# A change to a kernel

A Trainium2 kernel in Tile. Each change is traced through the code before it is run; then its result is given, and at the end why.

## The inputs

From the reference program:

~~~python
D_MODEL = 1024
BATCH = 1
SEQ = 1024
DEPTH = 2
N_A = max(1, DEPTH // 2)
N_B = DEPTH - N_A
D_CONV = D_MODEL
CONV_K = 3
N_HEADS = 16
HEAD_DIM = D_MODEL // N_HEADS
D_ATTN = N_HEADS * HEAD_DIM
Q_BLOCK = 128
EPS = 1e-6
kernel_name = "yoco_shortconv_stickbreaking_adaln"
_drawn_inputs = setup_inputs
def setup_inputs(seed: int = 0) -> dict:
    key = jax.random.key(seed)
    ks = jax.random.split(key, 20)
    D = D_MODEL
    nrm = lambda k, shape, s: jax.random.normal(k, shape, jnp.float32) * s
    return {
        "x": nrm(ks[0], (BATCH, SEQ, D), 1.0),
        "c": nrm(ks[1], (BATCH, D), 1.0),
        "a_mod_w": nrm(ks[2], (N_A, D, 3 * D), 0.02),
        "a_mod_b": nrm(ks[3], (N_A, 3 * D), 0.01),
        "a_norm_g": 1.0 + nrm(ks[4], (N_A, D), 0.02),
        "a_w_in": nrm(ks[5], (N_A, D, 4 * D_CONV), D ** -0.5),
        "a_conv_w": nrm(ks[6], (N_A, CONV_K, D_CONV), CONV_K ** -0.5),
        "a_w_out": nrm(ks[7], (N_A, D_CONV, D), D_CONV ** -0.5),
        "kv_mod_w": nrm(ks[8], (D, 2 * D), 0.02),
        "kv_mod_b": nrm(ks[9], (2 * D,), 0.01),
        "kv_norm_g": 1.0 + nrm(ks[10], (D,), 0.02),
        "w_kv": nrm(ks[11], (D, 2 * D_ATTN), D ** -0.5),
        "b_mod_w": nrm(ks[12], (N_B, D, 3 * D), 0.02),
        "b_mod_b": nrm(ks[13], (N_B, 3 * D), 0.01),
        "b_norm_g": 1.0 + nrm(ks[14], (N_B, D), 0.02),
        "b_w_qz": nrm(ks[15], (N_B, D, 2 * D_ATTN), D ** -0.5),
        "b_w_out": nrm(ks[16], (N_B, D_ATTN, D), D_ATTN ** -0.5),
        "final_norm_g": 1.0 + nrm(ks[17], (D,), 0.02),
    }
def setup_inputs(seed=0):
    import zlib
    import numpy as np
    out = dict(_drawn_inputs(seed))
    spreads = {}
    factors = {'a_mod_b': 3.91,
     'a_norm_g': 3.72,
     'kv_mod_b': 8.0,
     'kv_norm_g': 8.0,
     'b_mod_b': 8.0,
     'b_norm_g': 8.0,
     'final_norm_g': 2.885}
    for name, (base, spread) in spreads.items():
        noise = np.random.default_rng([zlib.crc32(name.encode()), seed]).standard_normal(out[name].shape)
        drawn = base * np.exp(spread * noise) if base else spread * noise
        out[name] = __import__('jax').numpy.asarray(drawn.astype(out[name].dtype))
    for name, factor in factors.items():
        out[name] = (out[name] * factor).astype(out[name].dtype)
    return out
~~~

## The kernel

This version passes the check below.

~~~python
import math
from contextlib import ExitStack
import concourse.bass as bass
import concourse.tile as tile
from concourse import mybir
from concourse._compat import with_exitstack
from concourse.masks import make_identity, make_upper_triangular
F32 = mybir.dt.float32
F32R = mybir.dt.float32r
AF = mybir.ActivationFunctionType
ALU = mybir.AluOpType
AX = mybir.AxisListType.X
P = 128
D = 1024
T = 1024
KT = D // P
HALF = 512
NH = T // HALF
DH = 64
NPAIR = 8
EPS = 1e-6
NSFX = 5
SPILL = NPAIR - 2
EARLY = 4
WARM = (6, 6, 3)
WARM_X = 8
REST = (0, 0, 4, 0, 0, 0, 0, 0)
CHUNKS = ((0, 512), (512, 768), (768, 1024))
C_C, C_AB, C_KVB, C_BB, C_AG, C_KVG, C_BG, C_FG, C_CW = 0, 8, 32, 48, 72, 80, 88, 96, 104
@with_exitstack
def decoder_kernel(ctx, tc, vecs, xT, a_mod, kv_mod, b_mod, w_in, w_out_a, w_kv, w_qz, w_out_b, outT):
    nc = tc.nc
    PSUM = bass.MemoryType.PSUM
    const = ctx.enter_context(tc.tile_pool(name="const", bufs=1))
    wpool = ctx.enter_context(tc.tile_pool(name="wpool", bufs=1))
    xk = ctx.enter_context(tc.tile_pool(name="xk", bufs=16))
    dram = ctx.enter_context(tc.tile_pool(name="dram", bufs=1, space=bass.MemoryType.DRAM))
    psum = ctx.enter_context(tc.tile_pool(name="psum", bufs=1, space=PSUM))
    PS_BUFS = {"mm": 2, "z": 2, "tr": 2, "o": 2}
    seq = [0]
    def ps_tile(tag):
        return psum.tile([P, HALF], F32, name=f"ps_{tag}", tag=tag, bufs=PS_BUFS[tag])
    def ps_any():
        tags = ("mm", "z", "tr")
        seq[0] += 1
        return ps_tile(tags[seq[0] % len(tags)])
    vec = const.tile([P, 128], F32, name="vec")
    nc.sync.dma_start(vec, vecs)
    ident = const.tile([P, P], F32, name="ident")
    make_identity(nc, ident)
    floor = const.tile([P, HALF + P], F32, name="floor")
    nc.gpsimd.memset(floor[:, :HALF], 0.0)
    make_upper_triangular(nc, floor[:, HALF:])
    minus = const.tile([P, 1], F32, name="minus")
    nc.gpsimd.memset(minus, -1.0)
    cs = const.tile([P, 8], F32, name="cs")
    nc.scalar.activation(cs, vec[:, C_C:C_C + 8], AF.Sigmoid)
    nc.vector.tensor_mul(cs, cs, vec[:, C_C:C_C + 8])
    one = const.tile([P, 1], F32, name="one")
    nc.gpsimd.memset(one, 1.0)
    x1_dram = dram.tile([KT, P, T], F32, name="x1_dram")
    og_dram = [dram.tile([NPAIR, P, T], F32, name=f"og_{part}") for part in ("hi", "lo")]
    def raw_tile():
        return wpool.tile([P, KT * P], F32, name="raw", tag="raw", bufs=3)
    def sum_groups(out, src):
        n = src.shape[1] // P
        for c0 in range(0, n, 4):
            w = min(4, n - c0)
            ps = ps_tile("o")
            for i in range(w):
                nc.tensor.transpose(ps[:, i * P:(i + 1) * P], src[:, (c0 + i) * P:(c0 + i + 1) * P], ident)
            nc.vector.tensor_reduce(out[:, c0:c0 + w], ps[:, :w * P].rearrange("p (n k) -> p n k", k=P), AX, ALU.add)
            yield slice(c0, c0 + w)
    def column_sums(out, src):
        for _ in sum_groups(out, src):
            pass
    def column_totals(terms, n):
        ps = ps_tile("o")[:, :n]
        for k, (src, factor) in enumerate(terms):
            for i in range(n):
                nc.tensor.matmul(ps[:, i:i + 1], lhsT=src[:, i * P:(i + 1) * P], rhs=factor,
                                 start=(k == 0 and i == 0), stop=(k == len(terms) - 1 and i == n - 1))
        return ps
    def gemv(w, part, stage=None):
        acc = tmp.tile([P, D], F32, name="gacc", tag="gacc", bufs=1)
        width = D if stage else HALF
        for kt in range(KT):
            for c0 in range(0, D, width):
                raw = stage() if stage else tmp.tile([P, HALF], F32, name="graw", tag="graw", bufs=3)
                nc.sync.dma_start(raw, w[kt * P:(kt + 1) * P, part * D + c0:part * D + c0 + width])
                sl = slice(c0, c0 + width)
                if kt == 0:
                    nc.vector.tensor_scalar(acc[:, sl], raw, cs[:, 0:1], None, op0=ALU.mult)
                else:
                    nc.vector.scalar_tensor_tensor(acc[:, sl], raw, cs[:, kt:kt + 1], acc[:, sl],
                                                   op0=ALU.mult, op1=ALU.add)
        return acc
    def warm(src, n):
        for _ in range(n):
            nc.tensor.matmul(ps_tile("z")[:, :P], lhsT=src[:, :P], rhs=src[:, :P], start=True, stop=True)
    def mod_vec(w, part, bias_col, name, stage=None, gain_col=None):
        acc = gemv(w, part, stage)
        s = const.tile([P, 8], F32, name="gsum", tag="gsum", bufs=2)
        v = const.tile([P, 8], F32, name=name)
        b0 = bias_col + 8 * part
        for c in sum_groups(s, acc):
            nc.vector.tensor_add(v[:, c], s[:, c], vec[:, b0 + c.start:b0 + c.stop])
            if gain_col is not None:
                nc.vector.scalar_tensor_tensor(v[:, c], v[:, c], 1.0, vec[:, gain_col + c.start:gain_col + c.stop],
                                               op0=ALU.add, op1=ALU.mult)
        return v
    def split(hi, lo, full, lo_eng):
        nc.scalar.activation(hi, full, AF.Copy)
        lo_eng.tensor_tensor(lo, full, hi.bitcast(F32), op=ALU.subtract)
    def load_weights(src, gain=None, hi_tag="whi", lo_tag="wlo", pool=None, bufs=2, stage=None, shift=None):
        raw = (stage or raw_tile)()
        nc.sync.dma_start(raw, src)
        hi = (pool or wpool).tile([P, KT * P], F32R, name="whi", tag=hi_tag, bufs=bufs)
        lo = (pool or wpool).tile([P, KT * P], F32R, name="wlo", tag=lo_tag, bufs=bufs)
        terms = raw if gain is None else scaled(raw, gain, shift)
        split(hi, lo, raw, nc.gpsimd)
        return terms, hi, lo
    def scaled(raw, gain, shift):
        terms = shift_terms(raw, shift)
        raw3 = raw.rearrange("p (k n) -> p k n", k=KT)
        nc.vector.tensor_tensor(raw3, raw3, gain.unsqueeze(2).broadcast_to([P, KT, P]), op=ALU.mult)
        return terms
    def shift_terms(raw, shift):
        acc = const.tile([P, P], F32, name="bacc", tag="bacc", bufs=3)
        nc.vector.tensor_scalar(acc, raw[:, 0:P], shift[:, 0:1], None, op0=ALU.mult)
        for kt in range(1, KT):
            nc.vector.scalar_tensor_tensor(
                acc, raw[:, kt * P:(kt + 1) * P], shift[:, kt:kt + 1], acc, op0=ALU.mult, op1=ALU.add)
        return acc
    def shift_bias(acc, tag):
        bias = const.tile([P, 1], F32, name="bias", tag="bias", bufs=8)
        ps = ps_tile(tag)
        nc.tensor.transpose(ps[:, :P], acc, ident)
        nc.vector.tensor_reduce(bias, ps[:, :P], AX, ALU.add)
        return bias
    def linear(ps, w, ah, al, sl, kts=range(KT)):
        hi, lo = w
        for kt in kts:
            wh, wl = hi[:, kt * P:(kt + 1) * P], lo[:, kt * P:(kt + 1) * P]
            nc.tensor.matmul(ps, lhsT=wh, rhs=ah[kt][:, sl], start=(kt == kts[0]), stop=False)
            nc.tensor.matmul(ps, lhsT=wh, rhs=al[kt][:, sl], start=False, stop=False)
            nc.tensor.matmul(ps, lhsT=wl, rhs=ah[kt][:, sl], start=False, stop=(kt == kts[-1]))
    def rms_columns(ssq, lo_t=0, hi_t=T, more=None, total=None):
        n = (hi_t - lo_t) // P
        v = const.tile([P, 8], F32, name="rv", tag="rv", bufs=2)[:, :n]
        y = const.tile([P, 8], F32, name="ry", tag="ry", bufs=2)[:, :n]
        t = const.tile([P, 8], F32, name="rt", tag="rt", bufs=2)[:, :n]
        if total is not None:
            pass
        elif more is None:
            column_sums(v, ssq[:, lo_t:hi_t])
            total = v
        else:
            total = column_totals([(ssq[:, lo_t:hi_t], one), (more, one)], n)
        nc.vector.tensor_scalar(v, total, 1.0 / D, EPS, op0=ALU.mult, op1=ALU.add)
        I32 = mybir.dt.int32
        nc.vector.tensor_scalar(t.bitcast(I32), v.bitcast(I32), 1, None, op0=ALU.arith_shift_right)
        nc.vector.tensor_scalar(y.bitcast(I32), t.bitcast(I32), -1.0, float(0x5F3759DF), op0=ALU.mult, op1=ALU.add)
        for _ in range(3):
            nc.vector.tensor_mul(t, y, y)
            nc.vector.scalar_tensor_tensor(t, t, -0.5, v, op0=ALU.mult, op1=ALU.mult)
            nc.vector.scalar_tensor_tensor(y, t, 1.5, y, op0=ALU.add, op1=ALU.mult)
        return y
    def row_block(y, c0, w):
        pb = ps_tile("o")
        for i in range(w):
            nc.tensor.transpose(pb[:, i * P:(i + 1) * P], y[:, c0 + i:c0 + i + 1].broadcast_to([P, P]), ident)
        return pb[:, :w * P]
    def rms_rows(y, rbc, lo_t=0, hi_t=T):
        n = (hi_t - lo_t) // P
        for c0 in range(0, n, 4):
            w = min(4, n - c0)
            nc.vector.tensor_copy(rbc[:, lo_t + c0 * P:lo_t + (c0 + w) * P], row_block(y, c0, w))
    def rms_scale(ssq, rbc, lo_t=0, hi_t=T):
        rms_rows(rms_columns(ssq, lo_t, hi_t), rbc, lo_t, hi_t)
    def halves():
        return [slice(h * HALF, (h + 1) * HALF) for h in range(NH)]
    papw = ExitStack()
    yk = papw.enter_context(tc.tile_pool(name="yk", bufs=16))
    tmp = papw.enter_context(tc.tile_pool(name="tmpa", bufs=1))
    def stile():
        return tmp.tile([P, HALF], F32, name="s", tag="s", bufs=10)
    rbc_a = const.tile([P, T], F32, name="rbc", tag="rbc", bufs=1)
    def ytile():
        return xk.tile([P, T], F32, name="stage", tag="xk")
    M_B, M_C, M_U, M_Z = 0, 1, 2, 3
    def gain_half(c, out):
        acc = tmp.tile([P, HALF], F32, name="hacc", tag="graw", bufs=3)
        cols = slice(D + c * HALF, D + (c + 1) * HALF)
        for kt in range(0, KT, 2):
            raw = ytile()
            nc.sync.dma_start(raw.rearrange("p (k n) -> p k n", k=2),
                              a_mod[kt * P:(kt + 2) * P, cols].rearrange("(k p) n -> p k n", p=P))
            for k, sl in enumerate(halves()):
                if kt + k == 0:
                    nc.vector.tensor_scalar(acc, raw[:, sl], cs[:, 0:1], None, op0=ALU.mult)
                else:
                    nc.vector.scalar_tensor_tensor(acc, raw[:, sl], cs[:, kt + k:kt + k + 1], acc,
                                                   op0=ALU.mult, op1=ALU.add)
            if c == 0 and kt // 2 < len(WARM):
                warm(raw, WARM[kt // 2])
            if kt + 2 < KT:
                yield
        column_sums(out, acc)
        b0 = C_AB + KT + 4 * c
        nc.vector.tensor_add(out, out, vec[:, b0:b0 + 4])
        nc.vector.scalar_tensor_tensor(out, out, 1.0, vec[:, C_AG + 4 * c:C_AG + 4 * c + 4], op0=ALU.add, op1=ALU.mult)
        yield
    gain_a = [const.tile([P, 4], F32, name=f"gain_a{c}") for c in range(2)]
    for _ in gain_half(0, gain_a[0]):
        pass
    rest = gain_half(1, gain_a[1])
    first = {M_C: load_weights(w_in[M_C * KT], stage=ytile)}
    xh, xl = [], []
    ssq = ps_tile("o")[:, :KT]
    for kt in range(KT):
        xr = ytile()
        nc.sync.dma_start(xr, xT[kt * P:(kt + 1) * P, :])
        if kt == 0:
            warm(xr, WARM_X)
        h = yk.tile([P, T], F32R, name="xh", tag="yk")
        l = yk.tile([P, T], F32R, name="xl", tag="yk")
        for sl in halves() if kt < 2 else (slice(0, T),):
            g = gain_a[kt // 4][:, kt % 4:kt % 4 + 1]
            nc.scalar.activation(h[:, sl], xr[:, sl], AF.Copy, scale=g)
            nc.vector.scalar_tensor_tensor(l[:, sl], xr[:, sl], g, h[:, sl].bitcast(F32), op0=ALU.mult, op1=ALU.subtract)
        xh.append(h)
        xl.append(l)
        if kt == 0:
            first[M_U] = load_weights(w_in[M_U * KT], stage=ytile)
        nc.scalar.activation(xr, xr, AF.Square)
        with tc.high_priority():
            for i in range(KT):
                nc.tensor.matmul(ssq[:, i:i + 1], lhsT=xr[:, i * P:(i + 1) * P], rhs=one,
                                 start=(kt == 0 and i == 0), stop=(kt == KT - 1 and i == KT - 1))
        if kt == 3:
            raw_b = ytile()
            nc.sync.dma_start(raw_b, w_in[M_B * KT])
        for _ in range(REST[kt]):
            next(rest)
        if kt == 3:
            hi_b, lo_b = (tmp.tile([P, 2 + T], F32R, name="wb", tag="v", bufs=2)[:, :T] for _ in range(2))
            split(hi_b, lo_b, raw_b, nc.gpsimd)
            first[M_B] = raw_b, hi_b, lo_b
    def lin(w):
        out = []
        for sl in halves():
            ps = ps_any()
            linear(ps, w, xh, xl, sl)
            out.append(ps)
        return out
    for m in (M_C, M_U):
        pss = lin(first[m][1:])
        first[m] = first[m][0], [stile() for _ in pss]
        for s, ps in zip(first[m][1], pss):
            nc.scalar.activation(s, ps, AF.Copy)
    with tc.high_priority():
        y_a = rms_columns(None, total=ssq)
        shift_a = mod_vec(a_mod, 0, C_AB, "shift_a", ytile)
        rms_rows(y_a, rbc_a)
    first[M_B] = first[M_B][0], lin(first[M_B][1:])
    def modulated(x, gain, rms, shift, hi, lo):
        nc.vector.scalar_tensor_tensor(x, x, gain, rms, op0=ALU.mult, op1=ALU.mult)
        nc.scalar.activation(hi, x, AF.Identity, bias=shift)
        nc.vector.scalar_tensor_tensor(lo, x, shift, hi.bitcast(F32), op0=ALU.add, op1=ALU.subtract)
    nh = [xk.tile([P, T], F32R, name="nh", tag="xk") for _ in range(KT)]
    nl = [xk.tile([P, T], F32R, name="nl", tag="xk") for _ in range(KT)]
    with tc.high_priority():
        for sl in halves():
            for kt in range(KT):
                x = stile()
                nc.sync.dma_start(x, xT[kt * P:(kt + 1) * P, sl])
                modulated(x, gain_a[kt // 4][:, kt % 4:kt % 4 + 1], rbc_a[:, sl], shift_a[:, kt:kt + 1],
                          nh[kt][:, sl], nl[kt][:, sl])
    PARTS = [("gate_a", a_mod, 2, C_AB, None), ("shift_kv", kv_mod, 0, C_KVB, None),
             ("gain_kv", kv_mod, 1, C_KVB, C_KVG), ("shift_b", b_mod, 0, C_BB, None),
             ("gain_b", b_mod, 1, C_BB, C_BG), ("gate_b", b_mod, 2, C_BB, None)]
    mods = {}
    def late(m):
        if m in first:
            raw, pss = first[m]
        else:
            w = load_weights(w_in[m * KT])
            raw, pss = w[0], lin(w[1:])
        out = []
        bias = shift_bias(shift_terms(raw, shift_a), "o")
        for sl, ps in zip(halves(), pss):
            s = ps if m in (M_C, M_U) else stile()
            nc.vector.tensor_mul(s, ps, rbc_a[:, sl])
            nc.scalar.activation(s, s, AF.Identity, bias=bias)
            out.append(s)
        return out
    def proj(m, j):
        if j == 0:
            return late(m)
        w = load_weights(w_in[m * KT + j])[1:]
        out = []
        for sl in halves():
            ps = ps_any()
            linear(ps, w, nh, nl, sl)
            out.append(ps)
        return out
    yh, yl = [], []
    for j in range(KT):
        def cw(i):
            c0 = C_CW + i * KT + j
            return vec[:, c0:c0 + 1]
        v = tmp.tile([P, 2 + T], F32, name="v", tag="v", bufs=2)
        nc.vector.memset(v[:, 0:2], 0.0)
        yh_j = yk.tile([P, T], F32R, name="yh", tag="yk")
        yl_j = yk.tile([P, T], F32R, name="yl", tag="yk")
        sc = proj(M_C, j)
        if j > 0:
            for h, ps in enumerate(sc):
                sc[h] = stile()
                nc.scalar.activation(sc[h], ps, AF.Copy)
        su = proj(M_U, j)
        if j == 0:
            ready = proj(M_B, 0), proj(M_Z, 0)
        cvs = []
        for h in range(NH):
            o = h * HALF
            nc.vector.tensor_mul(v[:, 2 + o:2 + o + HALF], su[h], sc[h])
            cv = stile()
            nc.scalar.activation(cv, v[:, 2 + o:2 + o + HALF], AF.Copy, scale=cw(2))
            nc.vector.scalar_tensor_tensor(cv, v[:, 1 + o:1 + o + HALF], cw(1), cv, op0=ALU.mult, op1=ALU.add)
            nc.vector.scalar_tensor_tensor(cv, v[:, o:o + HALF], cw(0), cv, op0=ALU.mult, op1=ALU.add)
            cvs.append(cv)
        sb = ready[0] if j == 0 else proj(M_B, j)
        for h in range(NH):
            nc.vector.tensor_mul(cvs[h], sb[h], cvs[h])
        sz = ready[1] if j == 0 else proj(M_Z, j)
        for h, sl in enumerate(halves()):
            sg = stile()
            nc.scalar.activation(sg, sz[h], AF.Sigmoid)
            nc.vector.tensor_mul(sg, sz[h], sg)
            nc.gpsimd.tensor_tensor(sg, sg, cvs[h], op=ALU.mult)
            split(yh_j[:, sl], yl_j[:, sl], sg, nc.gpsimd)
        yh.append(yh_j)
        yl.append(yl_j)
        if 2 <= j < 2 + len(PARTS):
            name, w, part, bcol, gcol = PARTS[j - 2]
            mods[name] = mod_vec(w, part, bcol, name, gain_col=gcol)
    rbc_b = const.tile([P, T], F32, name="rbc", tag="rbc", bufs=1)
    x1h = [xk.tile([P, T], F32R, name="x1h", tag="xk") for _ in range(KT)]
    x1l = [xk.tile([P, T], F32R, name="x1l", tag="xk") for _ in range(KT)]
    for sl in halves():
        ssq1 = tmp.tile([P, HALF], F32, name="ssq1", tag="graw", bufs=3)
        xs = []
        for j in range(KT):
            w = load_weights(w_out_a[j])[1:]
            xr = stile()
            xs.append(xr)
            nc.sync.dma_start(xr, xT[j * P:(j + 1) * P, sl])
            ps = ps_any()
            linear(ps, w, yh, yl, sl)
            nc.vector.scalar_tensor_tensor(xr, ps, mods["gate_a"][:, j:j + 1], xr, op0=ALU.mult, op1=ALU.add)
            nc.sync.dma_start(x1_dram[j, :, sl], xr)
            if j == 0:
                nc.scalar.activation(ssq1, xr, AF.Square)
            else:
                sq = tmp.tile([P, HALF], F32, name="sq1", tag="graw", bufs=3)
                nc.scalar.activation(sq, xr, AF.Square)
                nc.vector.tensor_add(ssq1, ssq1, sq)
        rms_scale(ssq1, rbc_b[:, sl], 0, HALF)
        for kt, x in enumerate(xs):
            nc.vector.tensor_mul(x, x, rbc_b[:, sl])
            split(x1h[kt][:, sl], x1l[kt][:, sl], x, nc.vector if sl.start and kt % 2 else nc.gpsimd)
        if sl.start == 0:
            def first_raw(raw, w, m):
                nc.sync.dma_start(raw, w)
                return raw, scaled(raw, mods["gain_" + m], mods["shift_" + m])
            firsts = [
                first_raw(tmp.tile([P, D], F32, name="raw1", tag="gacc", bufs=1), w_kv[0], "kv"),
                first_raw(tmp.tile([P, 2 + T], F32, name="raw1", tag="v", bufs=2)[:, :T], w_qz[0], "b"),
                first_raw(raw_tile(), w_kv[NPAIR], "kv")]
    def parts(raw, pool=wpool, tags=("whi", "wlo"), bufs=2):
        hi, lo = (pool.tile([P, KT * P], F32R, name=n, tag=t, bufs=bufs) for n, t in zip(("whi", "wlo"), tags))
        split(hi, lo, raw, nc.gpsimd)
        return hi, lo
    first_w = [parts(raw) for raw, _ in firsts[:2]]
    papw.close()
    att = ctx.enter_context(tc.tile_pool(name="att", bufs=1, reuse_waits="tile"))
    sfx = [att.tile([P, T + 1], F32, name=f"sfx{i}") for i in range(NSFX)]
    for t in sfx:
        nc.vector.memset(t[:, T:], 1.0)
    nrow = [0]
    vt = att.tile([P, 1 + HALF], F32, name="vt")
    def next_sfx():
        nrow[0] += 1
        return sfx[nrow[0] % NSFX]
    def prepared(src, gain, shift):
        terms, hi, lo = load_weights(src, gain, shift=shift)
        return with_bias((hi, lo), terms)
    def with_bias(w, terms):
        bias = []
        def late():
            if not bias:
                bias.append(shift_bias(terms, "mm"))
            return bias[0]
        return w, late
    def projected(w, sl, ps_get=lambda: ps_tile("mm")):
        ps = ps_get()
        linear(ps, w, x1h, x1l, sl)
        return ps
    def half(a):
        return slice(a * DH, (a + 1) * DH)
    def project_qkv(p):
        def qk_tile(name):
            return att.tile([P, T], F32R, name=name, tag="qk", bufs=10)
        def move(dst, src):
            nc.sync.dma_start(dst.bitcast(F32), src.bitcast(F32))
        def evacuate(src, bias, hi, lo):
            bias = bias()
            nc.scalar.activation(hi, src, AF.Identity, bias=bias)
            nc.vector.scalar_tensor_tensor(lo, src, bias, hi.bitcast(F32), op0=ALU.add, op1=ALU.subtract)
        A, B = half(0), half(1)
        kl = [qk_tile("kl") for _ in range(2)]
        kh = [qk_tile("kh") for _ in range(2)]
        def keys(sl, t, bias):
            evacuate(t, bias, kh[0][:, sl], kl[0][:, sl])
            for k in (kh, kl):
                move(k[1][A, sl], k[0][B, sl])
                move(k[1][B, sl], k[0][B, sl])
                move(k[0][B, sl], k[0][A, sl])
        qq = [qk_tile("qq") for _ in range(2)]
        def queries(sl, t, bias):
            ql = att.tile([P, HALF], F32, name="ql", tag="pt", bufs=2).bitcast(F32R)
            evacuate(t, bias, qq[0][:, sl], ql)
            move(qq[1][B, sl], qq[0][B, sl])
            move(qq[1][A, sl], ql[B])
            move(qq[0][B, sl], ql[A])
        vv = []
        def values(sl, src, bias):
            if sl.start == 0:
                nc.gpsimd.memset(vt[:, :1], 0.0)
            else:
                nc.gpsimd.tensor_copy(vt[:, :1], vt[:, HALF:])
            nc.scalar.activation(vt[:, 1:], src, AF.Identity, bias=bias())
            t = att.tile([P, HALF], F32, name="dv", tag="pt", bufs=2)
            nc.gpsimd.tensor_tensor(t, vt[:, :HALF], vt[:, 1:], op=ALU.subtract)
            ps = ps_tile("tr")
            for i in range(4):
                nc.tensor.transpose(ps[:, i * P:(i + 1) * P], t[:, i * P:(i + 1) * P], ident)
            v = att.tile([P, 4, 4, DH], F32R, name="vv", tag="vv", bufs=4)
            src = ps.rearrange("p (b a d) -> p b a d", b=4, a=2)
            nc.scalar.activation(v[:, :, 0::3, :], src, AF.Copy)
            nc.vector.tensor_tensor(v[:, :, 1:3, :], src, v[:, :, 0::3, :].bitcast(F32), op=ALU.subtract)
            vv.append(v)
        if p == 0:
            first_w.append(parts(firsts[2][0], att, ("vv", "vv"), 4))
            (kw, kb), (qw, qb), (vw, vb) = (with_bias(w, terms) for w, (_, terms) in zip(first_w, firsts))
            for sl in halves():
                keys(sl, projected(kw, sl, ps_any), kb)
                queries(sl, projected(qw, sl, ps_any), qb)
                values(sl, projected(vw, sl, ps_any), vb)
        else:
            kw, kb = prepared(w_kv[p], mods["gain_kv"], mods["shift_kv"])
            for sl in halves():
                keys(sl, projected(kw, sl), kb)
            qw, qb = prepared(w_qz[p], mods["gain_b"], mods["shift_b"])
            for sl in halves():
                queries(sl, projected(qw, sl), qb)
            vw, vb = prepared(w_kv[NPAIR + p], mods["gain_kv"], mods["shift_kv"])
            for sl in halves():
                values(sl, projected(vw, sl), vb)
        return [(kh[a], kl[a], qq[a]) for a in range(2)], vv
    SC = 1.0 / math.sqrt(DH)
    def attention(p, heads, vv):
        o = att.tile([P, T], F32, name="o", tag="o", bufs=2)
        for a in range(2):
            kh, kl, qq = heads[a]
            own, oth = half(a), half(1 - a)
            for g in range(4):
                if g % 2 == 0:
                    ops = ps_tile("o")
                ocol = (g % 2) * 2 * P
                first = True
                sf = [next_sfx() for _ in range(2)]
                for c in reversed(range(g // 2 + 1)):
                    c0 = c * HALF
                    rows = []
                    for r in range(2):
                        i = 2 * g + r
                        n = (i + 1) * P
                        w = min(HALF, n - c0)
                        qs = slice(i * P, (i + 1) * P)
                        zps = ps_tile("z")
                        nc.tensor.matmul(zps[:, :w], lhsT=qq[:, qs], rhs=kh[:, c0:c0 + w], start=True, stop=False)
                        nc.tensor.matmul(zps[:, :w], lhsT=qq[:, qs], rhs=kl[:, c0:c0 + w], start=False, stop=True)
                        s0 = T - n + c0
                        om = sf[r][:, s0:s0 + w]
                        nc.scalar.activation(om, zps[:, :w], AF.Sigmoid, scale=-SC)
                        rev = om[:, ::-1]
                        z0 = HALF + P - w if s0 + w == T else 0
                        nc.vector.tensor_tensor_scan(rev, rev, floor[:, z0:z0 + w][:, ::-1], sf[r][:, s0 + w:s0 + w + 1],
                                                     op0=ALU.mult, op1=ALU.max)
                        rows.append(om)
                    for jp in reversed(range(2 * c, min(2 * c + 2, g + 1))):
                        last = jp == g
                        w = 384 if last else 512
                        tp = ps_tile("tr")
                        blocks = [(2 * jp, 0), (2 * jp, 1)] + ([(2 * jp + 1, 1)] if last else [(2 * jp + 1, 0), (2 * jp + 1, 1)])
                        for s, (jb, r) in enumerate(blocks):
                            nc.tensor.transpose(tp[:, s * P:(s + 1) * P], rows[r][:, jb * P - c0:(jb + 1) * P - c0], ident)
                        ah = att.tile([P, HALF], F32R, name="ah", tag="ah", bufs=2)
                        al = att.tile([P, HALF], F32R, name="al", tag="al", bufs=2)
                        nc.scalar.activation(ah[:, :w], tp[:, :w], AF.Identity, bias=minus)
                        nc.vector.scalar_tensor_tensor(al[:, :w], tp[:, :w], -1.0, ah[:, :w].bitcast(F32),
                                                       op0=ALU.add, op1=ALU.subtract)
                        for jj in range(2):
                            jb = 2 * jp + jj
                            vs = vv[jb // 4][:, jb % 4, 2 * a:2 * a + 2, :].rearrange("p a d -> p (a d)")
                            if last and jj == 1:
                                rs, cols = slice(2 * P, 3 * P), slice(ocol + P, ocol + 2 * P)
                            else:
                                rs, cols = slice(jj * 2 * P, (jj + 1) * 2 * P), slice(ocol, ocol + 2 * P)
                            end = jp == 0 and jj == 1
                            nc.tensor.matmul(ops[:, cols], lhsT=vs, rhs=ah[:, rs], start=first, stop=False)
                            nc.tensor.matmul(ops[:, cols], lhsT=vs, rhs=al[:, rs], start=False, stop=end)
                            first = False
                if g % 2 == 1:
                    sl = slice((g // 2) * HALF, (g // 2 + 1) * HALF)
                    nc.scalar.activation(o[own, sl], ops[oth, :], AF.Copy)
                    nc.vector.tensor_add(o[own, sl], ops[own, :], o[own, sl])
        return o
    def silu_z(p):
        w, bias = prepared(w_qz[NPAIR + p], mods["gain_b"], mods["shift_b"])
        out = []
        for sl in halves():
            ps = projected(w, sl)
            t = att.tile([P, HALF], F32, name="sgb", tag="sz", bufs=3)
            nc.scalar.activation(t, ps, AF.Sigmoid, bias=bias())
            nc.vector.scalar_tensor_tensor(t, ps, bias(), t, op0=ALU.add, op1=ALU.mult)
            out.append((sl, t))
        return out
    def gate(p, o, pts):
        for sl, t in pts:
            nc.gpsimd.tensor_tensor(o[:, sl], o[:, sl], t, op=ALU.mult)
    cur = project_qkv(0)
    for p in range(NPAIR):
        o = attention(p, *cur)
        if p + 1 < NPAIR:
            sz = silu_z(p)
            gate(p, o, sz)
            if p < SPILL:
                for sl, t in sz:
                    nc.scalar.activation(t.bitcast(F32R), o[:, sl], AF.Copy)
                    nc.gpsimd.tensor_tensor(o[:, sl].bitcast(F32R), o[:, sl], t, op=ALU.subtract)
                    nc.sync.dma_start(og_dram[0][p, :, sl], t)
                    nc.sync.dma_start(og_dram[1][p, :, sl], o[:, sl])
            else:
                o_before = o
            cur = project_qkv(p + 1)
    sz = silu_z(NPAIR - 1)
    def og_split(full):
        h = xk.tile([P, T], F32R, name="oh", tag="xk")
        l = xk.tile([P, T], F32R, name="ol", tag="xk")
        split(h, l, full, nc.vector)
        oh.append(h)
        ol.append(l)
    def residual(j):
        x2 = att.tile([P, T], F32, name="x2", tag="qk", bufs=10)
        nc.sync.dma_start(x2, x1_dram[j])
        return x2
    def add_out(x2, j, sl, w, kts):
        ps = ps_any()[:, :sl.stop - sl.start]
        linear(ps, w, oh, ol, sl, kts)
        nc.vector.scalar_tensor_tensor(x2[:, sl], ps, mods["gate_b"][:, j:j + 1], x2[:, sl], op0=ALU.mult, op1=ALU.add)
    oh, ol = [], []
    ws = [load_weights(w_out_b[0])[1:]]
    for p in range(SPILL):
        for parts, src, name in ((oh, og_dram[0], "oh"), (ol, og_dram[1], "ol")):
            t = xk.tile([P, T], F32R, name=name, tag="xk")
            nc.sync.dma_start(t.bitcast(F32), src[p])
            parts.append(t)
    x2 = []
    for j in range(EARLY):
        if j > 0:
            ws.append(load_weights(w_out_b[j])[1:])
        x2.append(residual(j))
        for sl in halves():
            add_out(x2[j], j, sl, ws[j], range(SPILL))
    og_split(o_before)
    gate(NPAIR - 1, o, sz)
    og_split(o)
    last_w = {kt: load_weights(w_out_b[:, :, kt * P:(kt + 1) * P].rearrange("j p n -> p j n"))[1:]
              for kt in range(SPILL, KT)}
    ssq2 = att.tile([P, T], F32, name="ssq2", tag="o", bufs=2)
    rbc_c = const.tile([P, T], F32, name="rbc", tag="rbc", bufs=1)
    def squares(j, sl, keep=False):
        sq = None
        if j == 0:
            nc.scalar.activation(ssq2[:, sl], x2[j][:, sl], AF.Square)
        else:
            sq = att.tile([P, HALF], F32, name="sq2", tag="sz", bufs=3)[:, :sl.stop - sl.start]
            nc.scalar.activation(sq, x2[j][:, sl], AF.Square)
            if not keep:
                nc.vector.tensor_add(ssq2[:, sl], ssq2[:, sl], sq)
        nc.scalar.activation(x2[j][:, sl], x2[j][:, sl], AF.Copy, scale=vec[:, C_FG + j:C_FG + j + 1])
        return sq
    for j in range(EARLY):
        for sl in halves():
            ps = ps_any()
            k = slice(j * P, (j + 1) * P)
            for kt in range(SPILL, KT):
                hi, lo = last_w[kt]
                nc.tensor.matmul(ps, lhsT=hi[:, k], rhs=oh[kt][:, sl], start=(kt == SPILL), stop=False)
                nc.tensor.matmul(ps, lhsT=hi[:, k], rhs=ol[kt][:, sl], start=False, stop=False)
                nc.tensor.matmul(ps, lhsT=lo[:, k], rhs=oh[kt][:, sl], start=False, stop=(kt == KT - 1))
            nc.vector.scalar_tensor_tensor(x2[j][:, sl], ps, mods["gate_b"][:, j:j + 1], x2[j][:, sl],
                                           op0=ALU.mult, op1=ALU.add)
            squares(j, sl)
    def finish(sl):
        rms_scale(ssq2, rbc_c, sl.start, sl.stop)
        for j in range(KT):
            eng = nc.vector if j % 3 == 2 else nc.gpsimd
            eng.tensor_tensor(x2[j][:, sl], x2[j][:, sl], rbc_c[:, sl], op=ALU.mult)
            nc.sync.dma_start(outT[j * P:(j + 1) * P, sl], x2[j][:, sl])
    def finish_last(sl, sq):
        w = sl.stop - sl.start
        scale = row_block(rms_columns(ssq2, sl.start, sl.stop, sq), 0, w // P)
        for j in range(0, KT, 2):
            out = att.tile([P, 2, w], F32, name="out", tag=("ah", "al")[j // 2 % 2], bufs=2)
            for i in range(2):
                nc.vector.tensor_tensor(out[:, i], x2[j + i][:, sl], scale, op=ALU.mult)
            nc.sync.dma_start(outT[j * P:(j + 2) * P, sl].rearrange("(j p) t -> p j t", p=P), out)
    ws = {}
    for c, (a, b) in enumerate(CHUNKS):
        sl = slice(a, b)
        for j in range(EARLY, KT):
            if c == 0:
                ws[j] = load_weights(w_out_b[j], None, "vv", "vv", att, 4)[1:] if j >= KT - 2 else load_weights(w_out_b[j])[1:]
                x2.append(residual(j))
            add_out(x2[j], j, sl, ws[j], range(KT))
            sq = squares(j, sl, c == len(CHUNKS) - 1 and j == KT - 1)
        if c < len(CHUNKS) - 1:
            finish(sl)
        else:
            finish_last(sl, sq)
def kernel(**inputs):
    import numpy as np
    import concourse.bacc as bacc
    from concourse.bass_utils import run_bass_kernel_spmd
    g = {k: np.asarray(v) for k, v in inputs.items()}
    def cols(v):
        return v.reshape(-1, P).T
    def tiles(w):
        n = w.shape[1]
        return np.ascontiguousarray(w.reshape(KT, P, n // P, P).transpose(2, 1, 0, 3)).reshape(n // P, P, KT * P)
    vecs = np.concatenate([
        cols(g["c"]), cols(g["a_mod_b"]), cols(g["kv_mod_b"]), cols(g["b_mod_b"]), cols(g["a_norm_g"]),
        cols(g["kv_norm_g"]), cols(g["b_norm_g"]), cols(g["final_norm_g"]), cols(g["a_conv_w"]),
    ], axis=1)
    arrays = {
        "vecs": np.ascontiguousarray(vecs),
        "xT": np.ascontiguousarray(g["x"][0].T),
        "a_mod": np.ascontiguousarray(g["a_mod_w"][0]),
        "kv_mod": np.ascontiguousarray(g["kv_mod_w"]),
        "b_mod": np.ascontiguousarray(g["b_mod_w"][0]),
        "w_in": tiles(g["a_w_in"][0]),
        "w_out_a": tiles(g["a_w_out"][0]),
        "w_kv": tiles(g["w_kv"]),
        "w_qz": tiles(g["b_w_qz"][0]),
        "w_out_b": tiles(g["b_w_out"][0]),
    }
    nc = bacc.Bacc("TRN2", target_bir_lowering=False, num_devices=1)
    args = [nc.dram_tensor(k, a.shape, mybir.dt.from_np(a.dtype), kind="ExternalInput").ap()
            for k, a in arrays.items()]
    out = nc.dram_tensor("outT", (D, T), F32, kind="ExternalOutput").ap()
    with tile.TileContext(nc, schedule_with_timeline_sim=True) as tc:
        decoder_kernel(tc, *args, out)
    r = run_bass_kernel_spmd(nc, [arrays], core_ids=[0])
    return np.ascontiguousarray(r.results[0]["outT"].T)[None]
~~~

## The check

Each version is built for the chip and then run in the instruction-level simulator with its race detector on. The run must end, and the outputs must be finite and agree with the reference within bounds. A version can fail by a data race, a semaphore race, a deadlock, NaN or inf, wrong values, a read of memory that it has not written, or a refusal by the build. The simulator fills memory that was never written with NaN and refuses most reads of bytes that still belong to an earlier tile. Tile gives a tile its slot at its first write; tiles of one tag take their slots in the order in which the code first writes them, while other ready work may be reordered; a deadlock over slots is found when the kernel is built.

## Change 1, to the kernel above

~~~diff
--- before.py
+++ after.py
@@ -38,6 +38,7 @@
     psum = ctx.enter_context(tc.tile_pool(name="psum", bufs=1, space=PSUM))
     PS_BUFS = {"mm": 2, "z": 2, "tr": 2, "o": 2}
     seq = [0]
+    last = {}
     def ps_tile(tag):
         return psum.tile([P, HALF], F32, name=f"ps_{tag}", tag=tag, bufs=PS_BUFS[tag])
     def ps_any():
@@ -169,7 +170,7 @@
     def row_block(y, c0, w):
         pb = ps_tile("o")
         for i in range(w):
-            nc.tensor.transpose(pb[:, i * P:(i + 1) * P], y[:, c0 + i:c0 + i + 1].broadcast_to([P, P]), ident)
+            last["pe"] = nc.tensor.transpose(pb[:, i * P:(i + 1) * P], y[:, c0 + i:c0 + i + 1].broadcast_to([P, P]), ident)
         return pb[:, :w * P]
     def rms_rows(y, rbc, lo_t=0, hi_t=T):
         n = (hi_t - lo_t) // P
@@ -263,11 +264,12 @@
         y_a = rms_columns(None, total=ssq)
         shift_a = mod_vec(a_mod, 0, C_AB, "shift_a", ytile)
         rms_rows(y_a, rbc_a)
+    spread = last["pe"]
     first[M_B] = first[M_B][0], lin(first[M_B][1:])
     def modulated(x, gain, rms, shift, hi, lo):
         nc.vector.scalar_tensor_tensor(x, x, gain, rms, op0=ALU.mult, op1=ALU.mult)
         nc.scalar.activation(hi, x, AF.Identity, bias=shift)
-        nc.vector.scalar_tensor_tensor(lo, x, shift, hi.bitcast(F32), op0=ALU.add, op1=ALU.subtract)
+        last["row"] = nc.vector.scalar_tensor_tensor(lo, x, shift, hi.bitcast(F32), op0=ALU.add, op1=ALU.subtract)
     nh = [xk.tile([P, T], F32R, name="nh", tag="xk") for _ in range(KT)]
     nl = [xk.tile([P, T], F32R, name="nl", tag="xk") for _ in range(KT)]
     with tc.high_priority():
@@ -277,6 +279,9 @@
                 nc.sync.dma_start(x, xT[kt * P:(kt + 1) * P, sl])
                 modulated(x, gain_a[kt // 4][:, kt % 4:kt % 4 + 1], rbc_a[:, sl], shift_a[:, kt:kt + 1],
                           nh[kt][:, sl], nl[kt][:, sl])
+            if sl.start == 0:
+                first_rows = last["row"]
+    last_rows = last["row"]
     PARTS = [("gate_a", a_mod, 2, C_AB, None), ("shift_kv", kv_mod, 0, C_KVB, None),
              ("gain_kv", kv_mod, 1, C_KVB, C_KVG), ("shift_b", b_mod, 0, C_BB, None),
              ("gain_b", b_mod, 1, C_BB, C_BG), ("gate_b", b_mod, 2, C_BB, None)]
@@ -286,12 +291,15 @@
             raw, pss = first[m]
         else:
             w = load_weights(w_in[m * KT])
-            raw, pss = w[0], lin(w[1:])
+            with tc.issue_after(spread.ins):
+                raw, pss = w[0], lin(w[1:])
         out = []
-        bias = shift_bias(shift_terms(raw, shift_a), "o")
+        with tc.issue_after(last_rows.ins):
+            bias = shift_bias(shift_terms(raw, shift_a), "o")
         for sl, ps in zip(halves(), pss):
             s = ps if m in (M_C, M_U) else stile()
-            nc.vector.tensor_mul(s, ps, rbc_a[:, sl])
+            with tc.issue_after(first_rows.ins):
+                nc.vector.tensor_mul(s, ps, rbc_a[:, sl])
             nc.scalar.activation(s, s, AF.Identity, bias=bias)
             out.append(s)
         return out
@@ -345,7 +353,8 @@
         yl.append(yl_j)
         if 2 <= j < 2 + len(PARTS):
             name, w, part, bcol, gcol = PARTS[j - 2]
-            mods[name] = mod_vec(w, part, bcol, name, gain_col=gcol)
+            with tc.issue_after(last_rows.ins):
+                mods[name] = mod_vec(w, part, bcol, name, gain_col=gcol)
     rbc_b = const.tile([P, T], F32, name="rbc", tag="rbc", bufs=1)
     x1h = [xk.tile([P, T], F32R, name="x1h", tag="xk") for _ in range(KT)]
     x1l = [xk.tile([P, T], F32R, name="x1l", tag="xk") for _ in range(KT)]
~~~

### Trace

1. The diff in order.
 - `last = {}`: a Python dict; no buffer.
 - `row_block`: stores the handle of each PE transpose into PSUM tag "o"; the instruction is unchanged.
 - `spread = last["pe"]`: the last transpose of `rms_rows(y_a, rbc_a)`.
 - `modulated`: stores the VectorE handle of the write of `lo`, an `nl` tile in tag "xk".
 - `first_rows`, `last_rows`: the handles after sl 0 and sl 1, both at kt = 7, so both write `nl[7]`.
 - `late`, M_Z path: the matmuls of `lin` are queued behind `spread` (PE; tags z and tr).
 - `late`, bias: `shift_terms` and `shift_bias` are queued behind `last_rows` (VectorE; const tags bacc and bias; PSUM "o").
 - `late`, scaling: the `tensor_mul` by `rbc_a` is queued behind `first_rows`.
 - `mod_vec` for j = 2..7: its VectorE work is queued behind `last_rows`.
 No shape, index, slot count or operand changes.

2. Are the names bound where they are read? `last["pe"]` is set by `row_block` inside `rms_rows(y_a, rbc_a)`, traced before `spread = last["pe"]`. `last["row"]` is set by the `modulated` loop before `first_rows` and `last_rows`. `halves()` gives starts 0 and 512, so `if sl.start == 0` fires once. `attention` has its own `last = jp == g`, which is local to that function and leaves the dict alone. `late` runs only from `proj(m, 0)`, after all three handles exist. The names are sound.

3. Which instructions get an edge? `issue_after` adds a NoSync edge to the given instruction from each instruction traced in the block on that instruction's engine. `last_rows` is on VectorE. In `bias = shift_bias(shift_terms(raw, shift_a), "o")` the argument is evaluated inside the block, so the `tensor_scalar` and the seven `scalar_tensor_tensor` of `shift_terms` are covered, as is the `tensor_reduce` of `shift_bias`. The PE transpose of `shift_bias` is on another engine and has no such edge.

4. First added edge: can `lin` for M_Z block `spread`? `ps_any` starts with seq 1, so the tags run C: z, tr; U: mm, z; B: tr, mm; Z: z, tr. The third z and the third tr are needed by Z. Their older tiles are C's, emptied by `nc.scalar.activation(s, ps, AF.Copy)`, which does not depend on Z. `spread` itself needs `y_a` and tag "o", neither of which reads Z's product. The order spread, then Z matmuls, agrees with the data flow. This edge is harmless.

5. Third kind of edge: the shift terms behind `last_rows`. Question: does `last_rows` need anything that the shift terms must finish first? The edge points back in program order, so a cycle needs a slot whose earlier owner is still read later in the code. Tag "xk" has `bufs=16`. The users of that tag must be listed.

6. The nh and nl tiles are eight plus eight, all `tag="xk"`, and all sixteen are read by `linear(ps, w, nh, nl, sl)` for j = 1..7. None can be released before j = 7. They are therefore all live at once and fill every one of the 16 slots. First writes come in sl 0 in the order nh[0], nl[0], nh[1], nl[1], and so on to nh[7], nl[7].

7. Which older xk tiles remain unreleased then?
 - `first = {M_C: load_weights(w_in[M_C * KT], stage=ytile)}`: `raw = (stage or raw_tile)()` takes an xk slot, and with `gain` None, `terms = raw`. So `first[M_C][0]` is an xk tile.
 - `first[M_U] = load_weights(w_in[M_U * KT], stage=ytile)` at kt 0 is the same.
 - `raw_b = ytile()` at kt 3 is the same, kept as `first[M_B] = raw_b, hi_b, lo_b`.
 The later rebinding `first[m] = first[m][0], ...` keeps these raws. Their last reader is in `late`: `raw, pss = first[m]` and then `shift_terms(raw, shift_a)`, which reads `raw[:, 0:P]` up to `raw[:, kt * P:(kt + 1) * P]` for kt = 7.
 A tile's release depends on all its accessors, so three of the 16 slots stay taken until the three `shift_terms` calls have run. The xr tiles, the staging of `gain_half` and the eight staging tiles of `mod_vec(..., "shift_a", ytile)` have no readers beyond earlier code and go free.

8. Run of sl 0 with those counts: 16 − 3 = 13 slots can be given. nh[0], nl[0], ..., nh[5], nl[5] are 12 tiles; nh[6] is the 13th. nl[6], the 14th, waits for one raw; nh[7] for a second; nl[7] for the third. Whichever physical slots go first, the sixteenth tile needs all three raws released.

9. Did the code before the change have a way out? There `shift_terms(raw, shift_a)` needed only `raw`, `shift_a` and a bacc slot. bacc has 3 slots, and C, U and B take exactly three. VectorE could run those sums while the later nh and nl writes waited, so the three raws came free. `high_priority` orders ready work and is not a dependency.

10. After the change the sums carry an edge to `last_rows`. `last_rows` is the VectorE write of `nl[7][:, 512:1024]`. That tile's slot is assigned at its first write, `nl[7][:, 0:512]` in sl 0. So:
 - the first write of nl[7] needs the releases of raw C, raw U and raw B;
 - those releases need the three `shift_terms`;
 - each `shift_terms` must be placed after `last_rows`;
 - `last_rows` writes the second half of nl[7] and must follow its slot assignment.
 This is a closed cycle. An edge to `first_rows` alone would close it too, since that is the very first write of nl[7]. A NoSync edge adds no semaphore but still fixes placement order on VectorE, so no schedule escapes.

11. Could any link be absent? Could one raw already be free? Its read in `late` is the only source of the bias for m = C, U and B, and `proj(M_C, 0)`, `proj(M_U, 0)` and `proj(M_B, 0)` all run. Could an nh or nl tile be free early? No, j = 1 already reads all sixteen. Even a single held raw would suffice for the cycle.

12. Remaining edges. The `tensor_mul` behind `first_rows` reads `ps` or s tiles and `rbc_a`; it inherits the same blocked handle, so it stalls with it. `mod_vec` for j ≥ 2 comes after proj calls that need nh and nl anyway and stages through graw and gacc; it adds no new cycle. The M_Z raw lies in tag "raw" of wpool, outside this cycle. No operand legality or partition use changes anywhere.

13. Weighing: no fault of data or memory rules appears, and the slot cycle in xk is certain on every schedule. The forecast is that the scheduler runs out of ready instructions with nl[6] or its neighbours waiting for xk slots, a deadlock found while the kernel is built.

Verdict before the run: it deadlocks (chance of passing: 3 in 100).

### Result

The version deadlocked.

~~~text
DeadlockException: Deadlock detected!
Tile graw_1340 (needed by I-1341, InstDMACopy from kernel.py::91) is waiting for a slot of tag 'graw' (without tag= or offset=, a tile's tag is its name) of pool 'tmpa' (bufs=3); all of that tag's slots are held by graw_1331, graw_1334, graw_1337.
Tile nl_580 (needed by I-616, InstTensorScalarPtr from kernel.py::272) is waiting for a slot of tag 'xk' of pool 'xk' (bufs=16); all of that tag's slots are held by nh_566, nh_567, nh_568, nh_569, nh_570, nh_571, nh_572, nl_574, nl_575, nl_576, nl_577, nl_578, nl_579, stage_156, stage_187, stage_274.
Tile v_1074 (needed by I-1075, InstMemset from kernel.py::322) is waiting for a slot of tag 'v' (without tag= or offset=, a tile's tag is its name) of pool 'tmpa' (bufs=2); all of that tag's slots are held by v_662, v_818.
Tile whi_950 (needed by I-952, InstActivation from kernel.py::114) is waiting for a slot of tag 'whi' (without tag= or offset=, a tile's tag is its name) of pool 'wpool' (bufs=2); all of that tag's slots are held by whi_824, whi_884.
Tile raw_1078 (needed by I-1079, InstDMACopy from kernel.py::118) is waiting for a slot of tag 'raw' (without tag= or offset=, a tile's tag is its name) of pool 'wpool' (bufs=3); all of that tag's slots are held by raw_1006, raw_719, raw_948.
Tile ps_tr_888 (needed by I-889, InstMatmult from kernel.py::146) is waiting for a slot of tag 'tr' of pool 'psum' (bufs=2); all of that tag's slots are held by ps_tr_516, ps_tr_750.
Tile ps_mm_913 (needed by I-914, InstMatmult from kernel.py::146) is waiting for a slot of tag 'mm' of pool 'psum' (bufs=2); all of that tag's slots are held by ps_mm_541, ps_mm_828.
If the tiles on a line above must be live at the same time, raise bufs= for their tag or give some of them another tag.
  line 685, in kernel: with tile.TileContext(nc, schedule_with_timeline_sim=True) as tc:
~~~

## Trying a fix

Step 10 found this cycle: nl_580, first written by I-616, waits for tag xk, whose 16 slots include stage_156, stage_187 and stage_274, the C, U and B raws. Their last readers, in shift_terms, sit behind last_rows. Only those sums must leave the block; the reduction can stay.

~~~diff
--- before.py
+++ after.py
@@ -295,6 +295,7 @@
                 raw, pss = w[0], lin(w[1:])
         out = []
+        terms = shift_terms(raw, shift_a)
         with tc.issue_after(last_rows.ins):
-            bias = shift_bias(shift_terms(raw, shift_a), "o")
+            bias = shift_bias(terms, "o")
         for sl, ps in zip(halves(), pss):
             s = ps if m in (M_C, M_U) else stile()
~~~

The C, U and B sums need only raw, shift_a and the three bacc slots, so the three stage tiles go free before nl[7] is written. The held reductions keep at most two PSUM "o" tiles, and no row of nh or nl needs one. The fourth bacc slot comes from the C transpose, which has no edge. The remaining risk is a slot wait hidden behind the first, in tag s or o, which the counts make unlikely. Chance of passing: 90 in 100.

The patched version passed the check.

The pass confirms that, with the sums out of the block, the slots of "xk" come free and no second deadlock or race lay behind the first in the check; the patched version was not run on a chip. The `nl_580` of the message is nl[6], the 14th tile of step 8; the nl[7] of step 10 comes two places after it in the order of first writes. The patch cures the fault for the check. It gives up the edge on all four sums, M_Z's too, although that raw lies in tag "raw"; keeping the edge for M_Z alone was not tried. The reductions, the scaling and `mod_vec` keep theirs.

## Why change 1 failed

The deciding rule is that a tile gets its slot at its first write and gives it up only after all its accessors, while the edge of `issue_after` binds the order even where no data flows. It comes from Tile's stated rules and the code. The kernel before the change held the same raws, but its sums had no edge and could run early.

On a chip. The build stops while the instructions are being ordered, so no program exists and nothing reaches a chip.

The trace in hindsight. The forecast was right. Steps 6 to 10 decided it. Step 5 says "Third kind of edge: the shift terms"; in the diff they are the second edge in `late`. Step 12 closes the `mod_vec` edge with "comes after proj calls that need nh and nl anyway"; that is code order, not a dependency, since the message shows graw_1331, graw_1334 and graw_1337 already holding slots while nl_580 waits. Its "it adds no new cycle" was therefore not proved by that reason. The patched version keeps the edge unchanged and passed, so the conclusion holds for that version.

To carry over. When an ordering edge makes the reads of already staged tiles wait for another instruction, list the tiles those reads release and check whether the target, or anything it must follow, needs one of their slots at its first write.
